# A change to a kernel

A Trainium2 kernel in raw Bass. Each change is traced through the code before it is run; then its result is given, and at the end why.

## The inputs

From the reference program:

~~~python
D_MODEL = 1024
BATCH = 1
SEQ = 256
DEPTH = 2
DEC_BATCH = 8
DEC_SEQ = 1
PAST_LEN = 1024
PAGE_SIZE = 128
N_A_LAYERS = DEPTH // 2
N_B_LAYERS = DEPTH - N_A_LAYERS
CHUNK = 128
D_SGU = 2 * D_MODEL
SGU_GROUPS = 8
SGU_GROUP_DIM = D_SGU // SGU_GROUPS
N_HEADS = 16
QK_NOPE_DIM = 128
QK_ROPE_DIM = 64
V_HEAD_DIM = 128
Q_LORA_RANK = 384
KV_LORA_RANK = 256
ROPE_THETA = 10000.0
D_FF = -(-8 * D_MODEL // (3 * 256)) * 256
ATTN_SCALE = (QK_NOPE_DIM + QK_ROPE_DIM) ** -0.5
EPS = 1e-6
Q_BLOCK = 128
kernel_name = "yoco_chunk_sgu_mla_decoder_step"
_drawn_inputs = setup_inputs
def setup_inputs(seed: int = 0) -> dict:
    key = jax.random.key(seed)
    ks = jax.random.split(key, 26)
    f32 = jnp.float32
    def w(k, shape, fan_in):
        return jax.random.normal(k, shape, f32) * fan_in ** -0.5
    def gain(k, shape):
        return 1.0 + 0.05 * jax.random.normal(k, shape, f32)
    n_pages = PAST_LEN // PAGE_SIZE
    n_used = DEC_BATCH * n_pages
    n_phys = n_used + max(1, n_used // 4)
    perm = jax.random.permutation(ks[3], n_phys)[:n_used]
    page_table = perm.reshape(DEC_BATCH, n_pages).astype(jnp.int32)
    return {
        "x_prompt": jax.random.normal(ks[0], (BATCH, SEQ, D_MODEL), f32),
        "x_sample": jax.random.normal(ks[1], (DEC_BATCH, DEC_SEQ, D_MODEL), f32),
        "cache_kv_latent": jax.random.normal(ks[2], (n_phys, PAGE_SIZE, KV_LORA_RANK), f32),
        "cache_k_rope": jax.random.normal(ks[4], (n_phys, PAGE_SIZE, QK_ROPE_DIM), f32),
        "page_table": page_table,
        "norm_mix": gain(ks[5], (DEPTH, D_MODEL)),
        "sgu_w_in": w(ks[6], (N_A_LAYERS, D_MODEL, 2 * D_SGU), D_MODEL),
        "sgu_v_norm": gain(ks[7], (N_A_LAYERS, D_SGU)),
        "sgu_w_s": 0.5 * w(ks[8], (N_A_LAYERS, SGU_GROUPS, CHUNK, CHUNK), CHUNK),
        "sgu_b_s": 1.0 + 0.1 * jax.random.normal(ks[9], (N_A_LAYERS, SGU_GROUPS, CHUNK), f32),
        "sgu_w_out": w(ks[10], (N_A_LAYERS, D_SGU, D_MODEL), D_SGU),
        "norm_ffn": gain(ks[11], (DEPTH, D_MODEL)),
        "ffn_w_in": w(ks[12], (DEPTH, D_MODEL, 2 * D_FF), D_MODEL),
        "ffn_w_out": w(ks[13], (DEPTH, D_FF, D_MODEL), D_FF),
        "kv_norm": gain(ks[14], (D_MODEL,)),
        "w_dkv": w(ks[15], (D_MODEL, KV_LORA_RANK + QK_ROPE_DIM), D_MODEL),
        "kv_latent_norm": gain(ks[16], (KV_LORA_RANK,)),
        "w_uk": w(ks[17], (KV_LORA_RANK, N_HEADS, QK_NOPE_DIM), KV_LORA_RANK),
        "w_uv": w(ks[18], (KV_LORA_RANK, N_HEADS, V_HEAD_DIM), KV_LORA_RANK),
        "w_dq": w(ks[19], (N_B_LAYERS, D_MODEL, Q_LORA_RANK), D_MODEL),
        "q_norm": gain(ks[20], (N_B_LAYERS, Q_LORA_RANK)),
        "w_uq": w(ks[21], (N_B_LAYERS, Q_LORA_RANK, N_HEADS * (QK_NOPE_DIM + QK_ROPE_DIM)), Q_LORA_RANK),
        "w_o": w(ks[22], (N_B_LAYERS, N_HEADS * V_HEAD_DIM, D_MODEL), N_HEADS * V_HEAD_DIM),
        "final_norm": gain(ks[23], (D_MODEL,)),
    }
def setup_inputs(seed=0):
    import zlib
    import numpy as np
    out = dict(_drawn_inputs(seed))
    spreads = {}
    factors = {'q_norm': 8.0}
    for name, (base, spread) in spreads.items():
        noise = np.random.default_rng([zlib.crc32(name.encode()), seed]).standard_normal(out[name].shape)
        drawn = base * np.exp(spread * noise) if base else spread * noise
        out[name] = __import__('jax').numpy.asarray(drawn.astype(out[name].dtype))
    for name, factor in factors.items():
        out[name] = (out[name] * factor).astype(out[name].dtype)
    return out
~~~

## The kernel

This version passes the check below. Parts that the changes do not touch are left out, as marked.

~~~python
from contextlib import ExitStack
import numpy as np
import concourse.bass as bass
from concourse import mybir
F32 = mybir.dt.float32
F32R = mybir.dt.float32r
I32 = mybir.dt.int32
ACT = mybir.ActivationFunctionType
ALU = mybir.AluOpType
AX = mybir.AxisListType.X
P = 128
D = 1024
NP_, NS = 256, 8
T = NP_ + NS
KD = D // P
DS = 2048
KS = DS // P
GROUPS = 8
FF = 2816
KF = FF // P
H = 16
# ... lines 22 to 32 left out
NEG = -3.0e38
# ... lines 34 to 44 left out
for _name, _chunks, _slabs in (("v", KS, KS), ("u", KS, KS), ("so", KD, 2 * KD), ("fi0", 0, 2 * KF),
                               ("fo0", KD, FO * KD), ("dq", KQ, KQ), ("kv", 3, 3), ("qa", 0, 3 * PAIRS * KQ // BLK), ("pr", 0, PAIRS),
# ... lines 47 to 51 left out
NORMS = [("mix0", D, KD), ("v", DS, KS), ("ffn0", D, KD), ("mix1", D, KD), ("q", QR, KQ), ("lat", LAT, KL),
         ("ffn1", D, KD), ("final", D, KD)]
NQ = {name: q for q, (name, _, _) in enumerate(NORMS)}
# ... lines 55 to 58 left out
def wait(eng, sem, c, i=0, k=0):
    if isinstance(i, int):
        if c + k * i > 0:
            eng.wait_ge(sem, c + k * i)
    else:
        eng.wait_ge(sem, i * k + c if k else c)
def build(nc, xT, w_stream, w_uv, gains, v_gain, lat_gain, q_gain, wsT, ws00_in, bs, cosT, sinT, w_ukT, pages, table,
          y_out, c_out, kr_out, v_out):
    with ExitStack() as ctx:
        def sb(name, shape, dt=F32, c=ctx):
            return c.enter_context(nc.sbuf_tensor(name, shape, dt))
        def sem(name):
            return ctx.enter_context(nc.semaphore(name))
        ps = ctx.enter_context(nc.psum_tensor("ps", [P, 8, 512], F32))
# ... lines 73 to 76 left out
        xhi = sb("xhi", [P, KD, T], F32R)
        xlo = sb("xlo", [P, KD, T], F32R)
# ... lines 79 to 92 left out
        G = {"mix0": 0, "mix1": 1, "ffn0": 2, "ffn1": 3, "kv": 4, "final": 5}
        mask = sb("mask", [P, 3 * P])
# ... lines 95 to 97 left out
        mxh = sb("mxh", [P, 2, 2])
# ... lines 99 to 117 left out
            ghi = sb("ghi", [P, KS, T], F32R, a)
            glo = sb("glo", [P, KS, T], F32R, a)
        with ExitStack() as f:
            ahi = sb("ahi", [P, KF, T], F32R, f)
            alo = sb("alo", [P, KF, T], F32R, f)
            f_end = sb("f_end", [P, 1], c=f)
        with ExitStack() as g:
            x2_gap = sb("x2_gap", [P, X2_AT], c=g)
            x2hi = sb("x2hi", [P, KD, T], F32R, g)
            x2lo = sb("x2lo", [P, KD, T], F32R, g)
        ohi = sb("ohi", [P, H, T], F32R)
        olo = sb("olo", [P, H, T], F32R)
        qrb = sb("qrb", [P, H, NP_], F32R)
        cT = sb("cT", [P, KL, T])
# ... lines 132 to 152 stand in the diff
        ps_ = sq[:].rearrange("p a t -> p (a t)")[:, 0:2 * P]
        pT = sq[:].rearrange("p a t -> p (a t)")[:, 2 * P:4 * P].rearrange("p (b k) -> p b k", b=2)
        flat = work[:].rearrange("p a t -> p (a t)")
        os_ = flat[:, 0:NS * LAT].rearrange("p (s c) -> p s c", s=NS)
        qlt = flat[:, 0:4 * LAT].rearrange("p (a c) -> p a c", a=4)
        qrs = flat[:, 7 * T:7 * T + PAIRS * NS].rearrange("p (a s) -> p a s", a=PAIRS)
        last_pages = pg[:, BUFS - 1].rearrange("p g k -> p (g k)")
        ukT = last_pages[:, 0:H * LAT].rearrange("p (h c) -> p h c", h=H)
        uvraw = last_pages[:, 0:H * LAT].rearrange("p (h v) -> p h v", v=P)
        scratch = pg[:, 0].rearrange("p g k -> p (g k)")
        taken = [0]
        def room(p, n):
            taken[0] += n
            return scratch[0:p, taken[0] - n:taken[0]]
# ... lines 167 to 179 left out
        raw_ready = [sem(f"raw_ready{r}") for r in range(RING)]
        raw_first, hi_first, lo_first, xg_done, xga_done = map(sem, ("raw_first", "hi_first", "lo_first", "xg_done", "xga_done"))
        h_in = [sem(f"h_in{q}") for q in range(KD // 2)]
        gains_in, sgu_in, rope_in, uk_in, uv_in, tab_in = map(
            sem, ("gains_in", "sgu_in", "rope_in", "uk_in", "uv_in", "tab_in"))
        pages_ready = [sem(f"pages_ready{r}") for r in range(BUFS)]
        v_saved, ckr_saved, y_saved = map(sem, ("v_saved", "ckr_saved", "y_saved"))
        const_done, wsm_done = map(sem, ("const_done", "wsm_done"))
        hi_ready, lo_ready, slab_used = map(sem, ("hi_ready", "lo_ready", "slab_used"))
        psum_read = sem("psum_read")
        sq_done, acc_done, sum_done, root_done, norm_step, rms_ready = map(
            sem, ("sq_done", "acc_done", "sum_done", "root_done", "norm_step", "rms_ready"))
        xhi_done, xlo_done = map(sem, ("xhi_done", "xlo_done"))
        gelu_done, wshi_done, wslo_done, vsr_done, vs_done, vt_done, vthi_done, vtlo_done = map(
            sem, ("gelu_done", "wshi_done", "wslo_done", "vsr_done", "vs_done", "vt_done", "vthi_done", "vtlo_done"))
        mix_done, mixl_done, mixr_done, mbs_done, gt_done, ghi_done, glo_done = map(
            sem, ("mix_done", "mixl_done", "mixr_done", "mbs_done", "gt_done", "ghi_done", "glo_done"))
        mbc_done, gsc_done, usc_done = map(sem, ("mbc_done", "gsc_done", "usc_done"))
        silu_done, act_done, ahi_done, alo_done = map(sem, ("silu_done", "act_done", "ahi_done", "alo_done"))
        swap_done, cqr_done, lat_done, cqs_done, cqhi_done, cqlo_done, krs_done, krsin_done, krswap_done, krsum_done, kr_done, krhi_done, krlo_done = map(
            sem, ("swap_done", "cqr_done", "lat_done", "cqs_done", "cqhi_done", "cqlo_done", "krs_done", "krsin_done", "krswap_done", "krsum_done", "kr_done", "krhi_done",
                  "krlo_done"))
        gqs_done, c_done, ct_done, cthi_done, ctlo_done, zero_done = map(
            sem, ("gqs_done", "c_done", "ct_done", "cthi_done", "ctlo_done", "zero_done"))
        q_done, qnhi_done, qlow_done, rope_cos, rope_sin, rope_swap, qr_done, qrhi_done, qrlo_done = map(
            sem, ("q_done", "qnhi_done", "qlow_done", "rope_cos", "rope_sin", "rope_swap", "qr_done", "qrhi_done", "qrlo_done"))
        qns_done, qrs_done, qsr_done, ql_done, qla_done, qlb_done, qlt_done, qsla_done, qslb_done = map(
            sem, ("qns_done", "qrs_done", "qsr_done", "ql_done", "qla_done", "qlb_done", "qlt_done", "qsla_done",
# ... lines 208 to 215 stand in the diff
        new_done, nst_done, nsn_done, cns_done, wz_done, mn_done, dd_done, ww_done, sum_step, wt_done = map(
            sem, ("new_done", "nst_done", "nsn_done", "cns_done", "wz_done", "mn_done", "dd_done", "ww_done",
                  "sum_step", "wt_done"))
        wnd_done, wtt_done, selw_done, ol_done, olc_done, olt_done, ols_done, uvs_done, ov_done, ovt_done, ohis_done, olos_done = map(
            sem, ("wnd_done", "wtt_done", "selw_done", "ol_done", "olc_done", "olt_done", "ols_done", "uvs_done", "ov_done", "ovt_done",
                  "ohis_done", "olos_done"))
        y_done, hg_done = map(sem, ("y_done", "hg_done"))
        XB = (6, 7, 4, 5)
        LATER = 11
        X0 = {"mix0": 0, "ffn0": KD, "mix1": 2 * KD, "ffn1": 4 * KD}
        QA_S, QA_N = STAGES["qa"]
        PR_S = STAGES["pr"][0]
        WO_S = STAGES["wo"][0]
# ... lines 229 to 309 left out
        def _(pool):
# ... lines 311 to 327 left out
            pool.memset(mask[:], 0.0).then_inc(const_done, 1)
# ... lines 329 to 334 left out
            for at in (0, 2 * P):
                pool.affine_select(out=mask[:, at:at + P], in_=mask[:, at:at + P], compare_op=ALU.is_ge, fill=NEG,
                                   base=0, pattern=[[-1, P]], channel_multiplier=1).then_inc(const_done, 1)
            for sign in (1, -1):
                pool.affine_select(out=off_diag[:], in_=off_diag[:], compare_op=ALU.is_ge, fill=NEG, base=0,
# ... lines 340 to 347 left out
            for c in range(2):
                for half, (ready, done) in enumerate(((hi_first, lo_first), (hi_ready, lo_ready))):
                    w = slice(half * SLAB // 2, (half + 1) * SLAB // 2)
# ... lines 351 to 371 left out
        def _(act):
            def split(c, i=0, k=0):
# ... lines 374 to 377 left out
                act.activation(whi[:, c % RING, :], raw[:, c % RING, :], ACT.Copy).then_inc(hi_ready, 1)
# ... lines 379 to 385 left out
            def root(name, then=None):
# ... lines 387 to 389 left out
                act.activation(yr[:], ps[:, 4, 0:T], ACT.Abs_reciprocal_sqrt, bias=eps[:, 0:1],
                               scale=1.0 / NORMS[q][1]).then_inc(root_done, 1)
                if then:
                    table(then)
            def prepare(name, m, i=0, k=0):
# ... lines 395 to 398 left out
                else:
                    act.wait_ge(sq_done, SQ0[NQ[name]] + m + 1)
                    act.activation(h[:, at, :], h[:, at, :], ACT.Copy, scale=gn[:, G[name], at, :]).then_inc(hg_done, 1)
            def gained(name, at):
                act.activation(xhi[:, at, :], h[:, at, :], ACT.Copy,
                               scale=gn[:, G[name], at, :]).then_inc(xhi_done, 1)
                if name == "mix1":
                    act.activation(x2hi[:, at, :], h[:, at, :], ACT.Copy,
                                   scale=gn[:, G["kv"], at, :]).then_inc(xhi_done, 1)
# ... lines 408 to 413 left out
            def first_scaled(m):
                act.wait_ge(h_in[m // 2], 16)
                act.activation(ps[:, XB[m % 4], 0:T], h[:, m, :], ACT.Copy, scale=gn[:, G["mix0"], m, :]).then_inc(xga_done, 1)
            def first_high(m):
# ... lines 418 to 421 left out
                act.activation(xhi[:, m, :], ps[:, XB[m % 4], 0:T], ACT.Copy).then_inc(xhi_done, 1)
            def first_split(c, half, ready, done):
                act.wait_ge(ready, 16)
                w = slice(half * SLAB // 2, (half + 1) * SLAB // 2)
                act.activation(whi[:, c, w], raw[:, c, w], ACT.Copy).then_inc(done, 1)
# ... lines 427 to 447 left out
            def vt_hi(u_, i):
                wait(act, vt_done, u_ + 1, i, 4)
                act.activation(vthi[:, i * 4 + u_].rearrange("p a b -> p (a b)"), ps[:, 6 + u_ % 2, 0:NP_],
                               ACT.Copy).then_inc(vthi_done, 1)
            def v_chunk(u_, i):
# ... lines 453 to 458 left out
                act.activation(vsr[:, i * 4 + u_, :], v[:, u_ % 4, NP_:T], ACT.Copy).then_inc(vsr_done, 1)
# ... lines 460 to 477 left out
            act.activation(yv[:], ps[:, 4, 0:NS + 2], ACT.Abs_reciprocal_sqrt, bias=eps[:, 0:1], scale=1.0 / DS).then_inc(root_done, 1)
            split(KS + 1 + AHEAD)
            def mixing_high(half):
                for c in range(2):
                    act.activation(wsboth[:, c, 4 * half:4 * half + 4, 0], wsraw[:, 4 * half:4 * half + 4], ACT.Copy,
                                   scale=Rv[:, NS + c:NS + c + 1]).then_inc(wshi_done, 1)
# ... lines 484 to 491 left out
            def u_chunk(u_):
# ... lines 493 to 497 left out
                act.activation(ghi[:, u_, :], ps[:, 4 + u_ % 4, 0:T], ACT.Copy).then_inc(ghi_done, 1)
# ... lines 499 to 511 left out
            def ffn_in(layer):
                s0, n0 = STAGES[f"fi{layer}"]
                A0 = KF * layer
                def pair(w, i):
# ... lines 516 to 521 left out
                    act.activation(ahi[:, i * 2 + w, :], ps[:, (n0 + 2 * w + 1) % BANKS, 0:T],
                                   ACT.Copy).then_inc(ahi_done, 1)
# ... lines 524 to 549 left out
            for d in range(KQ):
                act.wait_ge(cqs_done, d + 1)
                act.activation(cqhi[:, d, :], ps[:, d, 0:T], ACT.Copy, scale=gq[:, d, :]).then_inc(cqhi_done, 1)
# ... lines 553 to 559 left out
            def turned_queries(p):
                act.wait_ge(qr_done, p + 1)
                act.activation(qrs[:, p, :], turned_bank(p)[:, NP_:T], ACT.Copy).then_inc(qrs_done, 1)
                for e in range(2):
                    r = slice(64 * e, 64 * e + 64)
                    act.activation(qrb[r, 2 * p + e, :], turned_bank(p)[r, 0:NP_], ACT.Copy).then_inc(qrhi_done, 1)
            def queries(p, done):
                for e in range(2):
                    x = 3 * p + 1 + e
                    wait_query(act, x)
                    act.activation(qns[:, 2 * p + e, :], ps[:, 1 + e, NP_:T], ACT.Copy).then_inc(qns_done, 1)
                    act.activation(ohi[:, 2 * p + e, :], ps[:, 1 + e, 0:T], ACT.Copy).then_inc(qnhi_done, 1)
                    done = splits_up_to(min(QA_S + KQ * x // BLK + AHEAD + 1, PR_S + AHEAD), done)
                return done
# ... lines 574 to 580 stand in the diff
            for g in range(1, PAIRS // 2):
                turned_queries(2 * g - 2)
                turned_queries(2 * g - 1)
                done = queries(2 * g, done)
                if g == 2:
                    act.wait_ge(c_done, KL)
                    act.activation(cThi[:], ps[:, 6:8, 0:NP_], ACT.Copy).then_inc(cthi_done, 1)
                done = queries(2 * g + 1, done)
                if g == 2:
                    act.activation(cT[:], ps[:, 6:8, 0:T], ACT.Copy).then_inc(ct_done, 1)
            def keys_high(p):
                act.wait_ge(k_done, p + 1)
                act.wait_ge(sc_done, 2 * p)
                act.activation(khi, key_views(4), ACT.Copy).then_inc(khi_done, 1)
            def values_high(p):
                act.wait_ge(slab_used, PR_S + p + 1)
                act.wait_ge(pv_done, p)
                act.activation(vhi, key_views(1), ACT.Copy).then_inc(vhi_done, 1)
            def exponentials(p, e):
                act.wait_ge(nm_done, 2 * p + e + 1)
                for part, (lo, hi_) in enumerate(((0, P), (P, 3 * P))):
                    act.activation(pr[:, e, lo:hi_], pr[:, e, lo:hi_], ACT.Exp, bias=nmh[:, e, part:part + 1],
                                   accum_out=rsh[:, e, part:part + 1]).then_inc(exp_done, 1)
            def turned_high(p, e):
                act.wait_ge(pt_done, 2 * p + e + 1)
                act.wait_ge(pv_done, p)
                act.activation(pthi[:, e, :], ps[:, 2 + e, 0:3 * P], ACT.Copy).then_inc(pthi_done, 1)
            def heads_high(p):
                act.wait_ge(pv_done, p + 1)
                act.activation(ohi[:, 2 * p:2 * p + 2, 0:NP_], key_views(0), ACT.Copy).then_inc(ohi_done, 1)
            def sample_exponentials(s):
                act.wait_ge(snm_done, s + 1)
                act.wait_ge(spt_done, s)
                act.activation(ps_, ps[:, 5, 0:2 * P], ACT.Exp, bias=nms[:, s:s + 1],
                               accum_out=rss[:, s:s + 1]).then_inc(sexp_done, 1)
            def sample_turned(s):
                act.wait_ge(spt_done, s + 1)
                act.wait_ge(spv_done, s)
                act.activation(pT, key_views(6)[:, :, 0:P], ACT.Copy).then_inc(ptc_done, 1)
            def sample_out(s):
                act.wait_ge(spv_done, s + 1)
                act.activation(os_[:, s, :], ps[:, 7, 0:LAT], ACT.Copy).then_inc(os_done, 1)
            turned_queries(PAIRS - 2)
            keys_high(0)
# ... lines 625 to 637 stand in the diff
                if p == PAIRS - 1:
                    act.wait_ge(uvs_done, 1)
                    act.activation(ov, ps[:, 6, :], ACT.Copy).then_inc(ov_done, 1)
                if p == PAIRS - 1:
                    act.wait_ge(ovt_done, 1)
                    act.activation(ohi[:, :, NP_:T], ps[:, 4, :].rearrange("p (h s) -> p h s", h=H)[:, :, 0:NS],
                                   ACT.Copy).then_inc(ohis_done, 1)
                values_high(p)
                if p and END[p - 1] is not None:
                    sample_out(END[p - 1])
                if p == JOIN + 1:
                    act.wait_ge(ol_done, 1)
                    act.activation(olt, ps[:, 7, :], ACT.Copy).then_inc(olc_done, 1)
                turned_high(p, 0)
# ... lines 652 to 672 left out
        def _(dve):
            def lo_of(out, full, hi):
                return dve.tensor_tensor(out, full, hi.bitcast(F32), ALU.subtract)
            def add_square(q, m, i=0, k=0):
# ... lines 677 to 686 left out
                dve.tensor_tensor(total[:] if last else acc, acc, sq[:, m % 2, :], ALU.add).then_inc(acc_done, 1)
            def inverse_root(name, R):
                refined(NQ[name], ps[:, 4, 0:T], yr[:], R[:])
            def refined(q, square, y, R):
                dve.wait_ge(root_done, q + 1)
                n = NORMS[q][1]
                dve.scalar_tensor_tensor(out=square, in0=square, scalar=n * EPS, in1=y, op0=ALU.add,
# ... lines 694 to 698 left out
                dve.scalar_tensor_tensor(out=R, in0=square, scalar=1.5, in1=y, op0=ALU.add,
# ... lines 700 to 708 left out
            def gained(name, m, at, i=0, k=0):
                per = 2 if name == "mix1" else 1
                for z, (gain, hi, lo) in enumerate(((name, xhi, xlo), ("kv", x2hi, x2lo))[:per]):
                    wait(dve, xhi_done, X0[name] + per * m + z + 1, i, per * k)
                    dve.scalar_tensor_tensor(out=lo[:, at, :], in0=h[:, at, :], scalar=gn[:, G[gain], at, :],
# ... lines 714 to 723 left out
            def first_low(m):
                dve.wait_ge(xhi_done, m + 1)
                lo_of(xlo[:, m, :], ps[:, XB[m % 4], 0:T], xhi[:, m, :]).then_inc(xlo_done, 1)
# ... lines 727 to 739 left out
            def vt_lo(u_, i):
                at = i * 4 + u_
                wait(dve, vthi_done, u_ + 1, i, 4)
                lo_of(vtlo[:, at].rearrange("p a b -> p (a b)"), ps[:, 6 + u_ % 2, 0:NP_],
# ... lines 744 to 767 left out
            def mixing_low(half):
                g = slice(4 * half, 4 * half + 4)
# ... lines 770 to 786 left out
            dve.tensor_tensor(by_group(mbs[:]), by_group(mbs[:]), bsb[:, :, 0:1].broadcast_to([P, GROUPS, 2 * NS]),
                              ALU.add).then_inc(mbs_done, 1)
            dve.wait_ge(mbs_done, 2)
            scaled_u(2, 0)
            def parts_added(u_, i):
# ... lines 792 to 796 left out
                dve.scalar_tensor_tensor(out=low, in0=below, scalar=gv[:, at, :],
                                         in1=bsb[:, i * 2 + u_ // 2, :].unsqueeze(1).broadcast_to([P, 2, P]),
                                         op0=ALU.mult, op1=ALU.add).then_inc(mixl_done, 1)
                wait(dve, mixl_done, u_ + 1, i, 4)
                dve.scalar_tensor_tensor(out=mixed, in0=mixed, scalar=gv[:, at, :], in1=low, op0=ALU.mult,
                                         op1=ALU.add).then_inc(mixr_done, 1)
# ... lines 803 to 810 left out
            def gated_low(u_, i):
                at = i * 4 + u_
                wait(dve, ghi_done, u_ + 1, i, 4)
                lo_of(glo[:, at, :], ps[:, 4 + u_ % 4, 0:T], ghi[:, at, :]).then_inc(glo_done, 1)
# ... lines 815 to 827 left out
            def residual(stage, name, per):
                s0, n0 = STAGES[stage]
                def chunk(m, i, k):
# ... lines 831 to 833 left out
                    dve.tensor_tensor(h[:, at, :], ps[:, bank, 0:T], h[:, at, :],
                                      ALU.add).then_inc(psum_read, 1)
# ... lines 836 to 838 left out
            def ffn_in(layer):
                s0, n0 = STAGES[f"fi{layer}"]
                A0 = KF * layer
                def pair(w, i):
# ... lines 843 to 852 left out
                    lo_of(alo[:, i * 2 + w, :], up, ahi[:, i * 2 + w, :]).then_inc(alo_done, 1)
# ... lines 854 to 883 left out
            def normed_low(d):
                dve.wait_ge(cqs_done, d + 1)
                dve.wait_ge(cqhi_done, d + 1)
                dve.scalar_tensor_tensor(out=cqlo[:, d, :], in0=ps[:, d, 0:T], scalar=gq[:, d, :],
                                         in1=cqhi[:, d, :].bitcast(F32), op0=ALU.mult,
# ... lines 889 to 898 left out
                add_square(NQ["lat"], e)
            kp = ps[:, 3, 0:T]
            dve.wait_ge(slab_used, s0 + 3)
            dve.tensor_tensor(kp, kp, Ra, ALU.mult).then_inc(krs_done, 1)
            dve.wait_ge(krs_done, 1)
            dve.wait_ge(cqlo_done, KQ)
            dve.tensor_tensor(Ra, kp, sinb, ALU.mult).then_inc(krsin_done, 1)
            dve.tensor_tensor(tt[:, 0, :], kp, cosb, ALU.mult).then_inc(psum_read, KQ + 3)
            def keys_turned():
                dve.wait_ge(krswap_done, 1)
                dve.wait_ge(psum_read, QA_N)
                dve.tensor_tensor(ps[:, 5, 0:T], ps[:, 5, 0:T], tt[:, 0, :], ALU.add).then_inc(krsum_done, 1)
            def keys_turned_low():
# ... lines 912 to 918 stand in the diff
                dve.scalar_tensor_tensor(out=chunk, in0=chunk, scalar=gl[:, c, :], in1=Rc, op0=ALU.mult,
                                         op1=ALU.mult).then_inc(c_done, 1)
            def latents_low():
                dve.wait_ge(cthi_done, 1)
                dve.wait_ge(ct_done, 1)
                dve.wait_ge(c_done, KL)
                lo_of(cTlo[:], ps[:, 6:8, 0:NP_], cThi[:]).then_inc(ctlo_done, 1)
            def query_rope(p):
                wait_query(dve, 3 * p)
                if p > 1:
                    dve.wait_ge(rope_swap, p - 1)
                    dve.wait_ge(qr_done, p - 1)
                dve.tensor_tensor(tt[:, 1 + p % 2, :], ps[:, 0, 0:T], sinb, ALU.mult).then_inc(rope_sin, 1)
                dve.tensor_tensor(sq[:, p % 2, :], ps[:, 0, 0:T], cosb, ALU.mult).then_inc(rope_cos, 1)
            def query_low(p, e):
                dve.wait_ge(qnhi_done, 2 * p + e + 1)
                lo_of(olo[:, 2 * p + e, :], ps[:, 1 + e, 0:T], ohi[:, 2 * p + e, :]).then_inc(qlow_done, 1)
            def query_turned(p):
                dve.wait_ge(rope_cos, p + 1)
                dve.wait_ge(rope_swap, p + 1)
                dve.tensor_tensor(turned_bank(p), turned_bank(p), sq[:, p % 2, :], ALU.add).then_inc(qr_done, 1)
            def query_turned_low(p):
                for e in range(2):
                    dve.wait_ge(qrhi_done, 2 * p + e + 1)
                    r, other = slice(64 * e, 64 * e + 64), slice(64 - 64 * e, 128 - 64 * e)
                    lo_of(qrb[other, 2 * p + e, :], turned_bank(p)[r, 0:NP_], qrb[r, 2 * p + e, :]).then_inc(qrlo_done, 1)
# ... lines 945 to 976 left out
            def keys_low(p):
                dve.wait_ge(khi_done, p + 1)
                dve.wait_ge(sc_done, 2 * p)
                lo_of(klo, key_views(4), khi).then_inc(klo_done, 1)
            keys_low(0)
            query_turned_low(PAIRS - 1)
            dve.wait_ge(ql_done, 2)
            dve.tensor_copy(qlt[:, 2:4, :], key_views(7)).then_inc(qlb_done, 1)
            dve.wait_ge(qrs_done, PAIRS)
            for z in range(2):
                for e in range(2):
                    dve.tensor_copy(qsr[64 * z:64 * z + 64, z].rearrange("p s (a e) -> p a s e", e=2)[:, :, :, e],
                                    qrs[64 * e:64 * e + 64]).then_inc(qsr_done, 1)
            def values_low(p):
                dve.wait_ge(vhi_done, p + 1)
                dve.wait_ge(pv_done, p)
                lo_of(vlo, key_views(1), vhi).then_inc(vlo_done, 1)
            def maximum(p, e):
# ... lines 995 to 1004 stand in the diff
                dve.wait_ge(exp_done, 2 * (2 * p + e) + 2)
                dve.reciprocal(rih[:, e, :], rsh[:, e, :]).then_inc(ri_done, 1)
                dve.wait_ge(ri_done, 2 * p + e + 1)
                for part, (lo, hi_) in enumerate(((0, P), (P, 3 * P))):
                    dve.tensor_scalar(pr[:, e, lo:hi_], pr[:, e, lo:hi_], rih[:, e, part:part + 1], None,
                                      ALU.mult).then_inc(pn_done, 1)
            def turned_low(p, e):
                dve.wait_ge(pthi_done, 2 * p + e + 1)
                dve.wait_ge(pv_done, p)
                lo_of(ptlo[:, e, :], ps[:, 2 + e, 0:3 * P], pthi[:, e, :]).then_inc(ptlo_done, 1)
            def heads_low(p):
                dve.wait_ge(ohi_done, p + 1)
                lo_of(olo[:, 2 * p:2 * p + 2, 0:NP_], key_views(0), ohi[:, 2 * p:2 * p + 2, 0:NP_]).then_inc(olo_done, 1)
# ... lines 1018 to 1021 left out
            def differences():
# ... lines 1023 to 1026 left out
                dve.tensor_tensor(nst, ps[0:NS, 5, 0:P].rearrange("p (s h) -> p s h", s=NS), off_diag[:],
                                  ALU.add).then_inc(nst_done, 1)
# ... lines 1029 to 1038 left out
            def weights():
# ... lines 1040 to 1042 left out
                dve.tensor_reduce(l4, lw.rearrange("p j h -> p h j"), AX, ALU.add).then_inc(sum_step, 1)
                dve.wait_ge(sum_step, 2)
                dve.tensor_tensor(ll, l4, ww[:, 4, :], ALU.add).then_inc(sum_step, 1)
                dve.wait_ge(sum_step, 3)
                dve.reciprocal(rr, ll).then_inc(sum_step, 1)
                dve.wait_ge(sum_step, 4)
                dve.wait_ge(wz_done, 1)
                dve.tensor_tensor(wn, ww[:, 4, :], rr, ALU.mult).then_inc(sum_step, 1)
                dve.tensor_tensor(wt[:, :, 0:H], ww[:, 0:4, :], rr.unsqueeze(1).broadcast_to([NS, 4, H]),
                                  ALU.mult).then_inc(wt_done, 1)
                dve.wait_ge(sum_step, 5)
                dve.tensor_tensor(wnd, on_diag[:], wn.unsqueeze(1).broadcast_to([NS, NS, H]), ALU.mult).then_inc(wnd_done, 1)
            def spread():
                dve.wait_ge(wtt_done, 1)
                dve.tensor_tensor(selw, strips[:].unsqueeze(1).broadcast_to([P, NS, H]),
                                  ps[:, 5, 3 * P:3 * P + NS].unsqueeze(2).broadcast_to([P, NS, H]),
                                  ALU.mult).then_inc(selw_done, 1)
            for p in range(PAIRS):
# ... lines 1061 to 1071 stand in the diff
                normal(p, 1)
                if p == PAIRS - 1:
                    dve.wait_ge(ohis_done, 1)
                    lo_of(olo[:, :, NP_:T], ps[:, 4, :].rearrange("p (h s) -> p h s", h=H)[:, :, 0:NS],
                          ohi[:, :, NP_:T]).then_inc(olos_done, 1)
                values_low(p)
                if MID[p] is not None:
                    sample_maximum(MID[p])
                turned_low(p, 0)
                turned_low(p, 1)
                if p < PAIRS - 1:
                    keys_low(p + 1)
                if p == JOIN:
                    differences()
# ... lines 1086 to 1101 left out
        def _(pe):
            def passes(out, whi_, wlo_, mhi, mlo, start, stop):
                pe.matmul(out, whi_, mhi, start=start, stop=False)
                pe.matmul(out, whi_, mlo, start=False, stop=False)
                return pe.matmul(out, wlo_, mhi, start=False, stop=stop)
            def main(c, n, blocks, rhs, i=0, ks=0, kn=0, ready=None, part=None, bank_free=True, bank=None):
                if bank_free and (not part or part[0] == 0):
                    wait(pe, psum_read, n - BANKS + 1, i, kn)
                out = ps[:, n % BANKS if bank is None else bank, 0:T]
                for b in range(*part or (blocks,)):
# ... lines 1112 to 1116 left out
                    w = slice(j * P, j * P + P)
                    last = passes(out, whi[:, s % RING, w], wlo[:, s % RING, w], *rhs(b), b == 0, b == blocks - 1)
# ... lines 1119 to 1125 left out
            x_of = lambda b: (xhi[:, b, :], xlo[:, b, :])
# ... lines 1127 to 1141 left out
            for b in range(KD // 2):
                pe.wait_ge(xlo_done, b + 1)
                w = slice(b * P, b * P + P)
                pe.matmul(ps[:, 0, 0:T], whi[:, 0, w], xhi[:, b, :], start=b == 0, stop=False)
                pe.matmul(ps[:, 0, 0:T], whi[:, 0, w], xlo[:, b, :], start=False, stop=False)
                busy(2 if b < 3 else 0)
            pe.wait_ge(lo_first, 1)
            for b in range(KD // 2):
                pe.matmul(ps[:, 0, 0:T], wlo[:, 0, b * P:b * P + P], xhi[:, b, :], start=False, stop=False)
            pe.wait_ge(lo_ready, 1)
            for b in range(KD // 2, KD):
                pe.wait_ge(xlo_done, b + 1)
                w = slice(b * P, b * P + P)
                last = passes(ps[:, 0, 0:T], whi[:, 0, w], wlo[:, 0, w], *x_of(b), False, b == KD - 1)
            last.then_inc(slab_used, 1)
            def high_first(c, before=None):
                if before:
                    norm_sum(before)
                halves = ((hi_first, lo_first), (hi_ready, lo_ready))
                for half, (ready, _) in enumerate(halves):
                    pe.wait_ge(*((ready, 2) if c == 1 else (hi_ready, c + 1)))
                    for b in range(4 * half, 4 * half + 4):
                        w = slice(b * P, b * P + P)
                        pe.matmul(ps[:, c, 0:T], whi[:, c, w], xhi[:, b, :], start=b == 0, stop=False)
                        pe.matmul(ps[:, c, 0:T], whi[:, c, w], xlo[:, b, :], start=False, stop=False)
                for half, (_, ready) in enumerate(halves):
                    pe.wait_ge(*((ready, 2) if c == 1 else (lo_ready, c + 1)))
                    for b in range(4 * half, 4 * half + 4):
                        last = pe.matmul(ps[:, c, 0:T], wlo[:, c, b * P:b * P + P], xhi[:, b, :], start=False,
# ... lines 1171 to 1175 left out
            for c, turned in enumerate(((0, 1), (2,), (3, 4), (5,))):
# ... lines 1177 to 1183 left out
            def mix(u_, i):
# ... lines 1185 to 1187 left out
                for c in range(2):
                    both = ps[:, 4 + u_ % 4, :].rearrange("p (h a t) -> p h a t", h=2, a=2)[:, :, c, :]
                    pe.matmul(both, vthi[:, at, c, :], wsboth[:, c, g], start=True, stop=False)
                    last = pe.matmul(both[:, 0], vtlo[:, at, c, :], wsboth[:, c, g, 0], start=False, stop=True)
# ... lines 1192 to 1218 left out
            def first_of_so(b0, b1):
                main(*STAGES["so"], KS, gated, ready=g_ready, part=(b0, b1))
# ... lines 1221 to 1260 left out
            def query_chunk(p, z):
# ... lines 1262 to 1268 left out
                for b in range(KQ):
# ... lines 1270 to 1275 left out
                    w = slice(j * P, j * P + P)
                    last = passes(ps[:, z, 0:T], whi[:, s % RING, w], wlo[:, s % RING, w],
                                  cqhi[:, b, :], cqlo[:, b, :], b == 0, b == KQ - 1)
# ... lines 1279 to 1282 left out
            def query_swap(p):
# ... lines 1284 to 1286 left out
                elif p == 1:
                    pe.wait_ge(krlo_done, 1)
# ... lines 1289 to 1309 left out
            def keys(p, e):
# ... lines 1311 to 1314 left out
                for c in range(KL):
                    w = slice((KL * e + c) * P, (KL * e + c + 1) * P)
                    last = passes(ps[:, 4, e * NP_:(e + 1) * NP_], whi[:, s, w], wlo[:, s, w], cThi[:, c, :],
# ... lines 1318 to 1320 left out
            def values(p):
                s = (PR_S + p) % RING
                if p:
                    pe.wait_ge(vlo_done, p)
                if p == JOIN + 1:
                    pe.wait_ge(cns_done, 1)
                for kb in range(2):
                    if kb and p == PAIRS - 1:
                        turn_sample_heads()
                    for c in range(KL):
                        w = slice((4 + 2 * c) * P, (6 + 2 * c) * P)
                        k = slice(kb * P, kb * P + P)
                        last = passes(ps[:, 1, kb * NP_:(kb + 1) * NP_], cThi[:, c, k], cTlo[:, c, k], whi[:, s, w],
                                      wlo[:, s, w], c == 0, c == KL - 1)
                last.then_inc(slab_used, 1)
            def scores(p):
                pe.wait_ge(klo_done, p + 1)
# ... lines 1338 to 1350 stand in the diff
                for b in range(3):
                    last = pe.transpose(ps[:, 2 + e, b * P:b * P + P], pr[:, e, b * P:b * P + P], ident[:])
                last.then_inc(pt_done, 1)
            def attend(p):
                if p:
                    pe.wait_ge(olo_done, p)
                pe.wait_ge(vlo_done, p + 1)
                for e in range(2):
                    pe.wait_ge(ptlo_done, 2 * p + e + 1)
                    w = slice(e * P, e * P + P)
                    passes(ps[:, 0, e * NP_:(e + 1) * NP_], vhi[:, 0, w], vlo[:, 0, w], pthi[:, e, 0:NP_],
                           ptlo[:, e, 0:NP_], True, False)
                    last = passes(ps[:, 0, e * NP_ + P:(e + 1) * NP_], vhi[:, 1, w], vlo[:, 1, w],
                                  pthi[:, e, NP_:3 * P], ptlo[:, e, NP_:3 * P], False, True)
# ... lines 1365 to 1377 left out
            def turn_sample_queries():
                pe.wait_ge(qla_done, 1)
                pe.wait_ge(qlb_done, 1)
                for c in range(KL):
                    for g in range(4):
                        last = pe.transpose(ps[:, 6 + c, g * P:(g + 1) * P], qlt[:, g, c * P:(c + 1) * P], ident[:])
                    last.then_inc(qlt_done, 1)
            def sample_scores(s):
                b = s % BUFS
                pe.wait_ge(pages_ready[b], 16 * PAGES * (s // BUFS + 1))
                if s == 0:
                    pe.wait_ge(qsla_done, 1)
# ... lines 1390 to 1396 left out
                for c in range(KL):
                    for j in range(4):
                        pe.matmul(strip(j), qsl[:, c, s, :], pg[:, b, 2 * j:2 * j + 2, c * P:(c + 1) * P], start=c == 0,
# ... lines 1400 to 1412 left out
            def sample_attend(s):
                pe.wait_ge(ptc_done, s + 1)
                if s:
                    pe.wait_ge(os_done, s)
# ... lines 1417 to 1421 left out
            def totals():
                pe.wait_ge(sexp_done, NS)
                pe.wait_ge(vlo_done, JOIN + 1)
                for c in range(KL):
                    pe.matmul(ps[0:NS, 5, 0:P], cT[:, c, NP_:T], qsl[:, c].rearrange("p s h -> p (s h)"), start=c == 0,
                              stop=False)
                pe.matmul(ps[0:NS, 5, 0:P], kr[:, NP_:T], qsr[:, 0].rearrange("p s h -> p (s h)"), start=False, stop=True)
                pe.transpose(ps[0:NS, 5, P:2 * P], nms[:], ident[:])
                pe.transpose(ps[0:NS, 5, 2 * P:3 * P], rss[:], ident[:])
                for c in range(KL):
                    last = pe.transpose(ps[0:NS, 1, c * P:(c + 1) * P], cT[:, c, NP_:T], ident[:])
                last.then_inc(new_done, 1)
            def turn_weights():
                pe.wait_ge(wt_done, 1)
                pe.transpose(ps[:, 5, 3 * P:3 * P + NS], wt.rearrange("p j h -> p (j h)"),
                             ident[0:NS, 0:NS]).then_inc(wtt_done, 1)
# ... lines 1438 to 1445 stand in the diff
                                         start=start, stop=not start)
                    return last
                def past_rows(a, start):
                    for j in range(4):
# ... lines 1450 to 1455 stand in the diff
                last.then_inc(ol_done, 1)
            def turn_latents():
                pe.wait_ge(olc_done, 1)
                for c in range(KL):
                    for a in range(2):
                        last = pe.transpose(ps[:, 5, (2 * c + a) * P:(2 * c + a + 1) * P],
                                            olt[:, a * LAT + c * P:a * LAT + (c + 1) * P], ident[:])
                last.then_inc(olt_done, 1)
            def sample_heads():
                pe.wait_ge(ptc_done, NS)
                pe.wait_ge(uv_in, 16)
                pe.wait_ge(ols_done, 1)
                for g in range(4):
# ... lines 1469 to 1480 left out
            headed = lambda b: (ohi[:, b, :], olo[:, b, :])
            def first_of_wo(b0, b1):
                main(*STAGES["wo"], KS, headed, ready=lambda b: pe.wait_ge(olo_done, b // 2 + 1), part=(b0, b1),
# ... lines 1484 to 1490 left out
            pe.wait_ge(krlo_done, 1)
# ... lines 1492 to 1542 left out
def kernel(**inputs):
# ... lines 1544 to 1548 left out
    parts = [_slabs(w_in[:, DS:], 1), _slabs(w_in[:, :DS], 1), _slabs(x["sgu_w_out"][0], 2)]
    def ffn(layer):
        w = x["ffn_w_in"][layer]
        both = np.stack([_slabs(w[:, :FF], 1), _slabs(w[:, FF:], 1)], axis=1)
        return [both.reshape(-1, P, SLAB), _slabs(x["ffn_w_out"][layer], FO)]
    parts += ffn(0)
    parts.append(_slabs(x["w_dq"][0], 1))
    parts.append(_slabs(np.concatenate([x["w_dkv"], x["w_dkv"][:, LAT:]], axis=1), 1))
# ... lines 1557 to 1562 left out
    parts.append(np.concatenate(blocks).reshape(-1, BLK, P, P).transpose(0, 2, 1, 3).reshape(-1, P, SLAB))
    uk, uv = (x[w].reshape(KL, P, H, P).transpose(2, 0, 1, 3) for w in ("w_uk", "w_uv"))
    for p in range(PAIRS):
        a, b = 2 * p, 2 * p + 1
        slab = np.concatenate([uk[a], uk[b], np.stack([uv[a, 0], uv[b, 0], uv[a, 1], uv[b, 1]])])
        parts.append(slab.transpose(1, 0, 2).reshape(1, P, SLAB))
    parts.append(_slabs(x["w_o"][0], 2))
    parts += ffn(1)
    w_stream = np.concatenate(parts, axis=0)
# ... lines 1572 to 1613 left out
~~~

## The check

Each version is built for the chip and then run in the instruction-level simulator with its race detector on. The run must end, and the outputs must be finite and agree with the reference within bounds. A version can fail by a data race, a semaphore race, a deadlock, NaN or inf, wrong values, a read of memory that it has not written, or a refusal by the build. The simulator fills memory that was never written with NaN and refuses most reads of bytes that still belong to an earlier tile. The race detector takes semaphore waits and drains, with what follows from them, as order. Queue order serves between TensorE's matmuls and transposes, except in the row-tile case below; on another engine it does not order a compute instruction's write after an earlier compute instruction's read, whatever the distance. It also counts as data races, when nothing orders them, two engines on one PSUM bank and 32-partition quadrant, reads included; two matmuls from different row tiles of one tiling mode into one bank and quadrant; and two Pool instructions in which different Q7 cores both read or both write the same 16 partitions, the cores being counted from each operand's start partition. A wait on an engine's compute instruction covers its earlier compute instructions. Most reads of SBUF or PSUM bytes last written under another tensor's name are refused, padding included.

## Change 1, to the kernel above

~~~diff
--- before.py
+++ after.py
@@ -132,21 +132,20 @@
         kr = sb("kr", [P, T])
         cThi = sb("cThi", [P, KL, NP_], F32R)
         cTlo = sb("cTlo", [P, KL, NP_], F32R)
-        krhi = sb("krhi", [P, NP_], F32R)
-        krlo = sb("krlo", [P, NP_], F32R)
+        krboth = sb("krboth", [P, 2, NP_], F32R)
         pg = sb("pg", [P, BUFS, PAGES, PAGE])
         qsl = sb("qsl", [P, KL, NS, H])
         qsr = sb("qsr", [P, 2, NS, H])
         qns = sb("qns", [P, H, NS])
+        krhi, krlo = krboth[:, 0], krboth[:, 1]
         swap = work[:, 6, 0:P]
-        def parts(x):
-            x = x.rearrange("p a b -> p (a b)")
-            return (x[:, 0:3 * T].rearrange("p (a b) -> p a b", a=3),
-                    x[:, 0:2 * NP_].rearrange("p (a b) -> p a b", a=2),
-                    x[:, 3 * T:3 * T + 6 * P].rearrange("p (a b) -> p a b", a=2),
-                    x[:, 3 * T + 6 * P:3 * T + 6 * P + 2 * NP_].rearrange("p (a b) -> p a b", a=2))
-        cqhi, vhi, pthi, khi = parts(xhi[:])
-        cqlo, vlo, ptlo, klo = parts(xlo[:])
+        halves = lambda x: x.rearrange("p (a k) -> p a k", a=2)
+        flat_hi, flat_lo = (x[:].rearrange("p a b -> p (a b)") for x in (xhi, xlo))
+        cqhi, cqlo = (x[:, 0:3 * T].rearrange("p (a b) -> p a b", a=3) for x in (flat_hi, flat_lo))
+        kboth = flat_hi[:, 0:4 * NP_].rearrange("p (l a k) -> p l a k", l=2, a=2)
+        khi, klo = kboth[:, 0], kboth[:, 1]
+        vhi, vlo = (halves(flat_lo[:, x * 2 * NP_:(x + 1) * 2 * NP_]) for x in range(2))
+        pthi, ptlo = (halves(x[:, 4 * NP_:4 * NP_ + 6 * P]) for x in (flat_hi, flat_lo))
         acc = ps[:, 5, 0:T]
         Rq = tt[:, 2, :]
         pr = tt[:].rearrange("p a t -> p (a t)")[:, 0:6 * P].rearrange("p (e k) -> p e k", e=2)
@@ -208,8 +207,8 @@
                   "qslb_done"))
         k_done, khi_done, klo_done, vhi_done, vlo_done = map(
             sem, ("k_done", "khi_done", "klo_done", "vhi_done", "vlo_done"))
-        sc_done, max_done, nm_done, exp_done, ri_done, pn_done, pt_done, pthi_done, ptlo_done = map(
-            sem, ("sc_done", "max_done", "nm_done", "exp_done", "ri_done", "pn_done", "pt_done", "pthi_done", "ptlo_done"))
+        sc_done, scl_done, max_done, nm_done, exp_done, ri_done, pn_done, pt_done, pthi_done, ptlo_done = map(
+            sem, ("sc_done", "scl_done", "max_done", "nm_done", "exp_done", "ri_done", "pn_done", "pt_done", "pthi_done", "ptlo_done"))
         pv_done, ohi_done, olo_done = map(sem, ("pv_done", "ohi_done", "olo_done"))
         ssc_done, snm_done, sexp_done, spt_done, ptc_done, spv_done, os_done = map(
             sem, ("ssc_done", "snm_done", "sexp_done", "spt_done", "ptc_done", "spv_done", "os_done"))
@@ -574,7 +573,7 @@
             done = queries(0, QA_S + AHEAD)
             root("lat")
             act.wait_ge(krsum_done, 1)
-            act.activation(krhi[:], ps[:, 5, 0:NP_], ACT.Copy).then_inc(krhi_done, 1)
+            act.activation(krhi, ps[:, 5, 0:NP_], ACT.Copy).then_inc(krhi_done, 1)
             act.activation(kr[:], ps[:, 5, 0:T], ACT.Copy).then_inc(kr_done, 1)
             done = queries(1, done)
             table(ACT.Exp)
@@ -625,13 +624,11 @@
             turned_queries(PAIRS - 1)
             act.wait_ge(ql_done, 1)
             act.activation(qlt[:, 0:2, :], key_views(6), ACT.Copy).then_inc(qla_done, 1)
+            act.wait_ge(qlt_done, 1)
+            act.activation(qsl[:, 0].rearrange("p s (g j) -> p s g j", j=4),
+                           ps[:, 6, :].rearrange("p (g j s) -> p s g j", g=4, j=4)[:, 0:NS], ACT.Copy).then_inc(qsla_done, 1)
             for p in range(PAIRS):
                 exponentials(p, 0)
-                if p == 0:
-                    act.wait_ge(qlt_done, 1)
-                    act.activation(qsl[:, 0].rearrange("p s (g j) -> p s g j", j=4),
-                                   ps[:, 6, :].rearrange("p (g j s) -> p s g j", g=4, j=4)[:, 0:NS],
-                                   ACT.Copy).then_inc(qsla_done, 1)
                 if p and END[p - 1] is not None:
                     sample_turned(END[p - 1])
                 exponentials(p, 1)
@@ -912,7 +909,7 @@
                 dve.wait_ge(krsum_done, 1)
                 kr_ready(dve)
                 dve.wait_ge(krhi_done, 1)
-                lo_of(krlo[:], ps[:, 5, 0:NP_], krhi[:]).then_inc(krlo_done, 1)
+                lo_of(krlo, ps[:, 5, 0:NP_], krhi).then_inc(krlo_done, 1)
             def latents(c):
                 dve.wait_ge(rms_ready, NQ["lat"] + 1)
                 chunk = ps[:, 6 + c, 0:T]
@@ -995,10 +992,13 @@
                 dve.wait_ge(sc_done, 2 * p + e + 1)
                 if p:
                     dve.wait_ge(pt_done, 2 * p + e - 1)
-                for part, (lo, hi_) in enumerate(((0, P), (P, 3 * P))):
-                    dve.tensor_tensor_reduce(out=pr[:, e, lo:hi_], in0=ps[:, 2 + e, lo:hi_], in1=mask[:, lo:hi_], scale=1.0,
-                                             scalar=NEG, op0=ALU.add, op1=ALU.max,
-                                             accum_out=mxh[:, e, part:part + 1]).then_inc(max_done, 1)
+                dve.tensor_tensor(pr[:, e, 0:P], ps[:, 2 + e, 3 * P:4 * P], mask[:, 0:P], ALU.add).then_inc(scl_done, 1)
+                dve.tensor_tensor_reduce(out=pr[:, e, P:3 * P], in0=ps[:, 2 + e, P:3 * P], in1=mask[:, P:3 * P], scale=1.0,
+                                         scalar=NEG, op0=ALU.add, op1=ALU.max,
+                                         accum_out=mxh[:, e, 1:2]).then_inc(max_done, 1)
+                dve.wait_ge(scl_done, 2 * p + e + 1)
+                dve.tensor_tensor_reduce(out=pr[:, e, 0:P], in0=ps[:, 2 + e, 0:P], in1=pr[:, e, 0:P], scale=1.0, scalar=NEG,
+                                         op0=ALU.add, op1=ALU.max, accum_out=mxh[:, e, 0:1]).then_inc(max_done, 1)
                 dve.wait_ge(max_done, 2 * (2 * p + e) + 2)
                 dve.tensor_scalar(nmh[:, e, :], mxh[:, e, :], -1.0, None, ALU.mult).then_inc(nm_done, 1)
             def normal(p, e):
@@ -1061,11 +1061,11 @@
                 if p == JOIN + 1:
                     weights()
                 maximum(p, 0)
-                maximum(p, 1)
                 if p == 0:
                     dve.wait_ge(qlt_done, 2)
                     dve.tensor_copy(qsl[:, 1].rearrange("p s (g j) -> p s g j", j=4),
                                     ps[:, 7, :].rearrange("p (g j s) -> p s g j", g=4, j=4)[:, 0:NS]).then_inc(qslb_done, 1)
+                maximum(p, 1)
                 if p == JOIN + 1:
                     spread()
                 normal(p, 0)
@@ -1338,13 +1338,16 @@
                 if p:
                     pe.wait_ge(ptlo_done, 2 * p)
                 for e in range(2):
-                    for lo, width, q0 in ((0, P, 0), (P, 2 * P, P)):
-                        out = ps[:, 2 + e, lo:lo + width]
-                        qs = slice(q0, q0 + P)
-                        passes(out, ohi[:, 2 * p + e, qs], olo[:, 2 * p + e, qs], khi[:, e, 0:width], klo[:, e, 0:width],
-                               True, False)
-                        pe.matmul(out, qrb[:, 2 * p + e, qs], krhi[:, 0:width], start=False, stop=False)
-                        last = pe.matmul(out, qrb[:, 2 * p + e, qs], krlo[:, 0:width], start=False, stop=True)
+                    both = ps[:, 2 + e, :].rearrange("p (h k) -> p h k", k=P)[:, 0:4:3]
+                    qs = slice(0, P)
+                    pe.matmul(both, ohi[:, 2 * p + e, qs], kboth[:, :, e, 0:P], start=True, stop=False)
+                    pe.matmul(both[:, 0], olo[:, 2 * p + e, qs], khi[:, e, 0:P], start=False, stop=False)
+                    pe.matmul(both, qrb[:, 2 * p + e, qs], krboth[:, :, 0:P], start=False, stop=True)
+                    out = ps[:, 2 + e, P:3 * P]
+                    qs = slice(P, 2 * P)
+                    passes(out, ohi[:, 2 * p + e, qs], olo[:, 2 * p + e, qs], khi[:, e, :], klo[:, e, :], True, False)
+                    pe.matmul(out, qrb[:, 2 * p + e, qs], krhi, start=False, stop=False)
+                    last = pe.matmul(out, qrb[:, 2 * p + e, qs], krlo, start=False, stop=True)
                     last.then_inc(sc_done, 1)
             def turn(p, e):
                 pe.wait_ge(pn_done, 2 * (2 * p + e) + 2)
@@ -1438,8 +1441,6 @@
             def sample_latents():
                 pe.wait_ge(cns_done, 1)
                 pe.wait_ge(wnd_done, 1)
-                pe.wait_ge(selw_done, 1)
-                pe.wait_ge(os_done, NS)
                 def new_rows(a, start):
                     for j in range(4):
                         last = pe.matmul(ps[32 * j:32 * j + H, 7, a * LAT:(a + 1) * LAT], wnd[:, 4 * a + j, :], cNs,
@@ -1450,6 +1451,8 @@
                         pe.matmul(ps[32 * j:32 * j + H, 7, a * LAT:(a + 1) * LAT], selw[:, 4 * a + j, :],
                                   os_[:, 4 * a + j, :], start=start, stop=not start)
                 new_rows(0, True)
+                pe.wait_ge(selw_done, 1)
+                pe.wait_ge(os_done, NS)
                 past_rows(0, False)
                 past_rows(1, True)
                 last = new_rows(1, False)
~~~

### Trace

1. The hunks in order.
- SBUF names: `krhi`, `krlo` become halves of `krboth`. `khi`, `klo` become `kboth` in `xhi` columns 0:1024. `vhi`, `vlo` move to `xlo` 0:1024, and `pthi`, `ptlo` to 1024:1792 of `xhi`, `xlo`.
- Semaphores: `scl_done` is added.
- ACT: `krhi` loses its brackets. The `qsl[:, 0]` copy from bank 6 moves ahead of `exponentials(0, 0)`.
- DVE: `krlo` loses its brackets. `maximum` adds columns 3P:4P of bank 2+e first. The `qsl[:, 1]` copy from bank 7 moves ahead of `maximum(0, 1)`.
- PE `scores`: the first query block uses one moving operand of two halves, with output columns 0:P and 3P:4P.
- PE `sample_latents`: the waits on `selw_done` and `os_done` move behind `new_rows(0, True)`.

2. Column arithmetic. `xhi` has 8*264 = 2112 columns per partition. `kboth` takes 0:1024, with l=0 at 0:512 and l=1 at 512:1024. `pthi` takes 1024:1792. In `xlo`, `vhi` is 0:512, `vlo` 512:1024 and `ptlo` 1024:1792. Nothing in this set overlaps. Shapes stay [P,2,256] and [P,2,384]. `krboth` has 512 columns, the sum of the two tensors removed, so SBUF does not grow. All views keep one tensor name, so no read crosses names.

3. Does the new `khi`, now over `cqhi` (0:792), overwrite operands of query matmuls still running? The old `khi` sat at 1560:2072 and had no such concern. ACT runs `queries` for p = 0, 1, then g = 1, 2, 3 gives 2 to 7. `queries(7)` waits for chunks 22 and 23, the last of 24, before reading banks 1 and 2. The body of `wait_query` is left out, but those reads need the finished chunks. `keys_high(0)` is issued after them on ACT. The Trainium skill's tensor page says matmuls complete in program order, so chunk 23 complete means every read of `cqhi` and `cqlo` is complete. `klo` waits `khi_done`, and `vhi` is written later on ACT still. Ordered.

4. Reuse between pairs. `keys_high(p)` and `keys_low(p)` wait `sc_done` at 2p: for p=1 that is 2, both heads of pair 0. For p=7 it is 14. `values_high(p)`, `values_low(p)`, `turned_high` and `turned_low` wait `pv_done` at p, the preceding attend. Every rewritten region has its last reader in one of these counts. `krhi` and `krlo` are written by the same ACT and DVE instructions as before, and the PE waits `krlo_done` before use.

5. `scores`, e=0. `ps[:, 2, :]` as (h k) with k=128 and `0:4:3` picks h=0 and h=3: columns 0:128 and 384:512, within one bank. The moving `kboth[:, :, e, 0:P]` is [P,2,128], as is `krboth[:, :, 0:P]`, N=256. The first matmul with `start=True` overwrites both halves: A = ohi·khi and B = ohi·klo. The second adds olo·khi to A. The third adds qrb·krhi to A and qrb·krlo to B. A+B holds exactly the five old products. Does the next `passes(out, ..., True, False)` on P:3P destroy A or B? The PSUM page says such a start clears the bits of the bank and not its data, and A and B receive no later addition. The values survive. The e=1 trip is the same in bank 3. Pair 7 has the same shapes.

6. Bank reuse. `scores(p)` waits `ptlo_done` at 2p, so bank 2+e has been read out. The turn into 0:3P waits `pn_done`, which follows the maximum that read 3P:4P. No reader of B remains when the bank changes hands.

7. `maximum(p, e)`. The DVE adds B and mask into `pr[:, e, 0:P]`, then reduces P:3P into `mxh[..., 1:2]`. It waits `scl_done` at 2p+e+1 (1, 2, ..., 16 at p=7, e=1, one increment per call), and then reduces A + `pr` in place. Each instruction has one PSUM tensor input. The in-place output equals its input pattern exactly. Masked entries are NEG plus small finite numbers, about -3.0e38, inside fp32. `max_done` still rises by 2 per call, and the wait 2*(2p+e)+2 covers both reductions before `nmh`.

8. Is the first write of `pr[:, e, 0:P]` ordered after its old readers? For p>0, `pt_done` at 2p+e-1 is the transpose of pair p-1, same e. That transpose follows `pn_done`, `exp_done` and `nm_done`, so the old reads of `mxh` are covered too. For p=0 the same tile is written no earlier in DVE order than before.

9. Does waiting `qlt_done` on ACT before `exponentials(0, 0)` close a cycle? The transposes wait `qla_done`, issued just before on ACT, and `qlb_done`, issued earlier on DVE. In the passing version DVE waits `qlt_done` 2 before `normal(0, 0)`, which feeds `turn(0, 0)`. Therefore the PE must issue the query transposes before `turn(0, 0)`, and they need no exponential. The DVE copy ahead of `maximum(0, 1)` needs only that same transpose. No cycle. ACT reads bank 6 after count 1 while the PE fills bank 7; those are different banks.

10. `sample_latents`. `new_rows(0, True)` writes bank 7 columns 0:256 without having waited `os_done` at 8. ACT's `sample_out(7)` reads exactly `ps[:, 7, 0:LAT]`. Is that read still ordered first? `wnd_done` comes from `weights()`, which consumes `ww`. The ACT exponential behind `ww_done` and the MID sample calls are in the omitted 652-672. ACT's loop head is printed through `turned_high(p, 0)` without that exponential, and `exponentials(JOIN + 1, 0)` depends on DVE work after `weights()`. So the exponential belongs at the tail of ACT's pair JOIN. `totals` needs eight `sexp_done`, and `differences()` depends on it, which puts sample 7 no later than the middle of pair JOIN. If it is END[JOIN-1], its `sample_out` is printed ahead of that tail, and the wait on `wnd_done` covers it. If it is MID[JOIN], the placement of its `sample_out` against the `ww` exponential is in the omitted lines. The printed lines show no unordered pair, but they do not prove this case either.

11. The other operands of `new_rows` are `wnd` and `cNs`, whose waits `wnd_done` and `cns_done` stay in front. `selw` and `os_` are first read in `past_rows(0, False)`, behind both moved waits. The start on the new rows is still first for a=0, so the flags are unchanged.

12. Weighing. The layout, the split sum, the counts and the moved copies all close. The riskiest new access is `new_rows(0, True)` on bank 7 against `sample_out(7)`. It is closed by `pe.wait_ge(wnd_done, 1)` through the ACT exponential if `sample_out(7)` precedes that exponential, as the pair structure suggests. A data race there is the main alternative. The forecast is a pass.

Verdict before the run: it passes the check (chance of passing: 77 in 100).

### Result

The version failed with a data race.

~~~text
PsumBankConflict: PSUM bank conflict (core 0): PE WRITE(ps) and the earlier Activation READ(ps) both use PSUM bank 7, partitions 0-31, and nothing orders them: the earlier instruction is Activation instruction #511 and engine PE is only synchronized with Activation instructions through #510.
Prior Instruction I-2647 : ACT Activation wait:S[spv_done]>=8 out=[dt.float32@work_set+1792:[[2112, 128], [1, 256]]] in=[dt.float32@ps_set+3584:[[4096, 128], [1, 256]], 0, 1, 0] func=ActivationFunctionType.Copy  update:S[os_done]++1
Current Instruction I-7840 :  PE Matmult wait:S[wnd_done]>=1 out=[dt.float32@ps_set+3584:[[4096, 16], [1, 256]]] in=[dt.float32@pg_set+656:[[13824, 8], [1, 256]], dt.float32@pg_set+400:[[13824, 8], [1, 16]]] start_tensor_calc=True stop_tensor_calc=False tile_size=(32, 32) tile_position=(0, 0) 
~~~

## Why change 1 failed

Another version passed the same check. Against the failing version:

~~~diff
--- before.py
+++ after.py
@@ -1441,6 +1441,7 @@
             def sample_latents():
                 pe.wait_ge(cns_done, 1)
                 pe.wait_ge(wnd_done, 1)
+                pe.wait_ge(os_done, NS)
                 def new_rows(a, start):
                     for j in range(4):
                         last = pe.matmul(ps[32 * j:32 * j + H, 7, a * LAT:(a + 1) * LAT], wnd[:, 4 * a + j, :], cNs,
@@ -1452,7 +1453,6 @@
                                   os_[:, 4 * a + j, :], start=start, stop=not start)
                 new_rows(0, True)
                 pe.wait_ge(selw_done, 1)
-                pe.wait_ge(os_done, NS)
                 past_rows(0, False)
                 past_rows(1, True)
                 last = new_rows(1, False)
~~~

Change 1 moved `pe.wait_ge(os_done, NS)` in `sample_latents` behind `new_rows(0, True)`. The first matmul of that call writes `ps[32 * j:32 * j + H, 7, a * LAT:(a + 1) * LAT]` with j=0, a=0: bank 7, columns 0:256, partitions 0 to 15. The ACT copy in `sample_out`, `act.activation(os_[:, s, :], ps[:, 7, 0:LAT], ACT.Copy)`, reads the same columns. The message shows the copy waiting `spv_done` at 8, so it is sample 7. The matmul waits `wnd_done` at 1, and with that and its earlier waits the PE is ordered after ACT only through #510; the copy is #511, one instruction later. Of the waits in `sample_latents`, only `os_done` reaching 8 orders that read before the write, and the PE now waits for it after `new_rows`.

The deciding rule is in the check and the message: two engines on one PSUM bank and 32-partition quadrant need an order.

The passing version adds `pe.wait_ge(os_done, NS)` before `new_rows` and drops the later one. That is a cure, since the copy must finish before bank 7 is written. The later wait on `selw_done` stays where it was.

A chip would be harmed if the two overlap (not run): the PSUM page says they raise `PSUM_COLLISION`, and colliding reads mostly return wrong data. Even without a collision, the matmul could overwrite sample 7's output before `os_` receives it.

The trace in hindsight. Step 10 found the right pair and then let it go. It found the order only for the case that sample 7 is `END[JOIN-1]` and left the case `MID[JOIN]` unproved. Step 12 then took the exponential behind `wnd_done` to come after `sample_out(7)` on ACT, "as the pair structure suggests", and counted the access as closed. That is the false step: the message shows that `wnd_done` reaches ACT at most up to the instruction before the copy.

The printed code gave enough to forecast a likely race, though not to prove one. `weights()`, from `lw.rearrange(...)` to `wnd`, names no `os_`; `wnd` needs weights, while `os_` is a separate ACT result from bank 7. The only printed signal of that copy is `os_done`, and the diff removes its wait from in front of a start matmul into `ps[:, 7, 0:LAT]`. `wnd_done` could replace it only by an accident of ACT placement.

Step 10's sentence "The printed lines show no unordered pair" holds only because the ACT placement that decides it is in omitted lines. It was no ground for a pass: writer, reader and the moved wait are all printed, and no printed wait takes the place of the moved one.

To carry over. When a wait is moved behind a matmul that writes PSUM, list every engine read of that bank which the wait released. Each that shares a 32-partition quadrant with the write needs an order from what still stands in front, shown in code and not inferred from another engine's likely placement.
